# A change to a kernel

A Trainium2 kernel in raw Bass. Each change is traced through the code before it is run; then its result is given, and at the end why.

## The inputs

From the reference program:

~~~python
D_MODEL = 1024
BATCH = 1
SEQ = 512
DEPTH = 1
DEC_BATCH = 8
DEC_SEQ = 16
PAST_LEN = 512
CHUNK = 64
Q_BLOCK = 128
HEAD_DIM = 64
A_HEADS = 8
A_KV_HEADS = 2
A_REP = A_HEADS // A_KV_HEADS
IDX_HEADS = 4
IDX_DIM = 64
TOPK_MAX = 256
B_HEADS = 8
N_BRANCH = 2
ROPE_THETA = 10000.0
N_EXPERTS = 16
N_GROUPS = 4
EXP_PER_GROUP = N_EXPERTS // N_GROUPS
TOP_K = 2
D_EXPERT = 512
RMS_EPS = 1e-6
A_WIDTH = A_HEADS * HEAD_DIM
B_WIDTH = B_HEADS * HEAD_DIM
IN_SIZES = (A_WIDTH, A_KV_HEADS * HEAD_DIM, A_KV_HEADS * HEAD_DIM, IDX_HEADS * IDX_DIM, IDX_DIM,
            IDX_HEADS, B_WIDTH, B_WIDTH, B_WIDTH, N_BRANCH * D_MODEL)
N_IN = sum(IN_SIZES)
kernel_name = "hybrid_dsa_stickbreak_moe_stream_step"
_drawn_inputs = setup_inputs
def setup_inputs(seed: int = 0) -> dict:
    key = jax.random.key(seed)
    ks = jax.random.split(key, 24)
    def nrm(k, shape, scale):
        return jax.random.normal(k, shape, jnp.float32) * scale
    return {
        "x_prompt": nrm(ks[0], (BATCH, SEQ, D_MODEL), 1.0),
        "x_sample": nrm(ks[1], (DEC_BATCH, DEC_SEQ, D_MODEL), 1.0),
        "cache_a_k": nrm(ks[2], (DEPTH, DEC_BATCH, PAST_LEN, A_KV_HEADS, HEAD_DIM), 1.0),
        "cache_a_v": nrm(ks[3], (DEPTH, DEC_BATCH, PAST_LEN, A_KV_HEADS, HEAD_DIM), 1.0),
        "cache_idx_k": nrm(ks[4], (DEPTH, DEC_BATCH, PAST_LEN, IDX_DIM), 1.0),
        "cache_b_k": nrm(ks[5], (DEPTH, DEC_BATCH, PAST_LEN, B_HEADS, HEAD_DIM), 1.0),
        "cache_b_v": nrm(ks[6], (DEPTH, DEC_BATCH, PAST_LEN, B_HEADS, HEAD_DIM), 1.0),
        "c_prompt": nrm(ks[7], (BATCH, D_MODEL), 1.0),
        "c_sample": nrm(ks[8], (DEC_BATCH, D_MODEL), 1.0),
        "norm1_g": 1.0 + nrm(ks[9], (DEPTH, D_MODEL), 0.02),
        "norm2_g": 1.0 + nrm(ks[10], (DEPTH, D_MODEL), 0.02),
        "w_ada": nrm(ks[11], (DEPTH, D_MODEL, 6 * D_MODEL), 0.5 * D_MODEL ** -0.5),
        "b_ada": nrm(ks[12], (DEPTH, 6 * D_MODEL), 0.01),
        "w_in": nrm(ks[13], (DEPTH, D_MODEL, N_IN), D_MODEL ** -0.5),
        "qn_g": 1.0 + nrm(ks[14], (DEPTH, HEAD_DIM), 0.02),
        "kn_g": 1.0 + nrm(ks[15], (DEPTH, HEAD_DIM), 0.02),
        "w_branch_a": nrm(ks[16], (DEPTH, A_WIDTH, D_MODEL), A_WIDTH ** -0.5),
        "w_branch_b": nrm(ks[17], (DEPTH, B_WIDTH, D_MODEL), B_WIDTH ** -0.5),
        "w_out": nrm(ks[18], (DEPTH, D_MODEL, D_MODEL), D_MODEL ** -0.5),
        "w_router": nrm(ks[19], (D_MODEL, N_EXPERTS), D_MODEL ** -0.5),
        "b_router": nrm(ks[20], (N_EXPERTS,), 0.01),
        "w_exp_gate": nrm(ks[21], (DEPTH, N_EXPERTS, D_MODEL, D_EXPERT), D_MODEL ** -0.5),
        "w_exp_up": nrm(ks[22], (DEPTH, N_EXPERTS, D_MODEL, D_EXPERT), D_MODEL ** -0.5),
        "w_exp_down": nrm(ks[23], (DEPTH, N_EXPERTS, D_EXPERT, D_MODEL), D_EXPERT ** -0.5),
    }
def setup_inputs(seed=0):
    import zlib
    import numpy as np
    out = dict(_drawn_inputs(seed))
    spreads = {}
    factors = {'norm1_g': 2.948, 'qn_g': 8.0, 'kn_g': 3.014}
    for name, (base, spread) in spreads.items():
        noise = np.random.default_rng([zlib.crc32(name.encode()), seed]).standard_normal(out[name].shape)
        drawn = base * np.exp(spread * noise) if base else spread * noise
        out[name] = __import__('jax').numpy.asarray(drawn.astype(out[name].dtype))
    for name, factor in factors.items():
        out[name] = (out[name] * factor).astype(out[name].dtype)
    return out
~~~

## The kernel

This version passes the check below. Parts that the changes do not touch are left out, as marked.

~~~python
from contextlib import ExitStack
import numpy as np
import concourse.bass as bass
from concourse import mybir
F32 = mybir.dt.float32
BF16 = mybir.dt.bfloat16
I32 = mybir.dt.int32
U32 = mybir.dt.uint32
ALU = mybir.AluOpType
ACT = mybir.ActivationFunctionType
X = mybir.AxisListType.X
P = 128
D = 1024
KD = D // P
SEQ = 512
DEC_B, DEC_S, PAST = 8, 16, 512
NT = SEQ // P + DEC_B * DEC_S // P
TOK = NT * P
SMP = NT - 1
HD = 64
# ... lines 21 to 24 left out
NE, NG, EPG = 16, 4, 4
# ... lines 26 to 29 left out
EPS = 1e-6
# ... lines 31 to 34 left out
BIG = 1e30
OUT_OF_REACH = -3.0e38
# ... lines 37 to 44 stand in the diff
NSLAB = 4
O_F = NSLAB * SLAB
O_QB = O_F + 5120
O_KB = O_QB + 2560
O_VB = O_KB + 2560
O_VA = O_VB + 2560
O_OA = O_VA + 640
# ... lines 52 to 58 stand in the diff
O_ST = O_MB + 960
O_TMP = O_ST + 180
N_TMP = 9830
MEM = O_TMP + N_TMP
def host_constants():
    i = np.arange(P)
    ident = np.eye(P, dtype=np.float32)
    neg_tri = -(i[:, None] >= i[None, :]).astype(np.float32)
    neg_ones = -np.ones((P, P), np.float32)
    own = (i[:, None] // DEC_S) == (i[None, :] // DEC_S)
    own_batch = np.where(own, 0.0, OUT_OF_REACH).astype(np.float32)
    cf = np.zeros((P, NCF), np.float32)
# ... lines 71 to 86 stand in the diff
    cb[:, 256:384] = np.where((i[None, :] // CHUNK) <= (i[:, None] // CHUNK), 0.0, -BIG)
    cb[:, 384:512] = (i[:, None] < i[None, :])
# ... lines 89 to 104 left out
def build(nc, a, o, scratch):
    ctx = ExitStack()
    with ctx:
        def sem(name):
            return ctx.enter_context(nc.semaphore(name))
        mem = ctx.enter_context(nc.sbuf_tensor("mem", [P, MEM], F32))
        ps = ctx.enter_context(nc.psum_tensor("ps", [P, 8 * 512], F32))
        def view(at, n, pat=None, **dims):
            v = mem[:, at:at + n]
            return v if pat is None else v.rearrange(pat, **dims)
        def bview(at, n, pat=None, **dims):
# ... lines 116 to 123 left out
        slab_no = {s: n for n, s in enumerate(slabs)}
# ... lines 125 to 140 left out
        ident = view(O_CF, 128)
        neg_tri = view(O_CF + 128, 128)
        neg_ones = view(O_CF + 256, 128)
# ... lines 144 to 155 stand in the diff
        before_b = bview(O_CB + 192, 128)
        ones_b = bview(O_CB + 256, 128)
# ... lines 158 to 162 left out
        st = O_ST
# ... lines 164 to 212 left out
        sg = [[view(O_TMP + 7168 + 640 * i + 320 * j, 320) for j in range(2)] for i in range(2)]
        gb = [[view(O_TMP + 8448 + 640 * i + 320 * j, 320) for j in range(2)] for i in range(2)]
# ... lines 215 to 226 stand in the diff
            R4[name] = view(rt + 20 * n, 20, "p (t g) -> p t g", t=NT)
        rt += 160
# ... lines 229 to 237 left out
        den = view(rt + 40, 5); rden = view(rt + 45, 5)
        ew = [view(rt + 50 + 5 * i, 5) for i in range(2)]
# ... lines 240 to 268 stand in the diff
            return ps[:, 512 * i:512 * i + n]
        xp = a["x_prompt"].rearrange("b s d -> (b s) d")
# ... lines 271 to 276 stand in the diff
        rows2["y"] = (o[0].rearrange("b s d -> (b s) d"), o[1].rearrange("b s d -> (b s) d"))
        def out_rows(name, t):
# ... lines 279 to 282 left out
        def slab_moves(s, n):
# ... lines 284 to 302 left out
            if s[0] in ("ak", "av"):
                v = f.rearrange("p (b c n) -> p b c n", b=DEC_B, c=4)
                src = a["cache_a_k" if s[0] == "ak" else "cache_a_v"][0].rearrange("b (c p) h d -> b p c (h d)", p=P)
# ... lines 306 to 419 left out
        def result(eng, key):
            eng.wait_ge(full[place[key][0]], nfull[key])
            return bank(place[key][0])
# ... lines 423 to 432 left out
        m9_st, kb_st, h2_st = ((m9_st0, m9_st1), (kb_st0, kb_st1),
                                      (h2_st0, h2_st1))
        ro_st = (ro_st0, ro_st1)
        act_did, dve_did, pool_did = sem("act_did"), sem("dve_did"), sem("pool_did")
        (s9_ready, s9T_ready, m9_raw, m9_ready, h_sums, h_ready, sq_ready, ss10_ready,
         rms10_ready, ro_ready, qibd_ready, relu_used, kbt_ready, vb_ready, mask_ready) = (
            sem(n) for n in "s9_ready s9T_ready m9_raw m9_ready h_sums h_ready sq_ready ss10_ready "
                            "rms10_ready ro_ready qibd_ready relu_used "
                            " kbt_ready vb_ready mask_ready".split())
        (qabd_ready, nmax_ready, exp_ready, prob_ready, pT_act, pT_dve, av_done) = (
            sem(n) for n in " qabd_ready nmax_ready exp_ready prob_ready pT_act pT_dve av_done".split())
        (qbbd_ready, z_full, l_ready, sp_ready, cum_full, att_ready, kcT_act, kcT_dve, bv_done, ob_ready, ob_full,
         zq_full, zq_ready) = (
            sem(n) for n in "qbbd_ready z_full l_ready sp_ready cum_full att_ready kcT_act kcT_dve bv_done ob_ready "
                            "ob_full zq_full zq_ready".split())
        (sg_ready, gb_ready, merged, merge_read, x1_ready, sum2_ready, h2_ready, h2T_ready, e_in, e_out,
         sel_ready, jobs_ready, slots_ready, wo_done) = (
# ... lines 450 to 462 stand in the diff
        class Own:
            def __init__(self, eng, s):
# ... lines 465 to 468 left out
            def settle(self):
                self.eng.wait_ge(self.s, self.n)
        def bcast(v, shape, axis):
            return v.unsqueeze(axis).broadcast_to(shape)
# ... lines 473 to 487 left out
        def _(sp):
# ... lines 489 to 491 left out
            for j in range(4):
                q = slice(32 * j, 32 * j + 32)
                for dst, src, n in ((b9, a["b_ada"], 12), (g9[:, 0:2, :], a["norm1_g"], 2), (g9[:, 2:4, :], a["norm2_g"], 2)):
                    row = src.rearrange("a (i j n) -> a j i n", i=n, j=4)[:, j]
                    sp.dma_start(dst[q], row.broadcast_to([32, n, P])).then_inc(bg_ld, 16)
            for n, s in enumerate(slabs):
                if n >= NSLAB:
                    sp.wait_ge(slab_used, n - NSLAB + 1)
                for dst, src in slab_moves(s, n):
                    sp.dma_start(dst, src).then_inc(slab_ld[n % NSLAB], 16)
                if n == NSLAB - 1:
                    sp.dma_start(xt[:, 0:SMP, :], xp.rearrange("(t p) n -> p t n", p=P)).then_inc(x_ld, 16)
                    sp.dma_start(xt[:, SMP, :], xs).then_inc(x_ld, 16)
                    ada_rows(sp, 0, 4, m9_first_st)
                    sp.wait_ge(m9_first_st, 64)
                    spread(sp, bc1, 0, 2048, bc1_ld, bc1_prompt_ld)
                if n == NSLAB:
                    sp.dma_start(view(O_CB, NCB // 2), a["const_b"]).then_inc(cb_ld, 16)
                if s == ("brb",):
                    sp.wait_ge(bv_done, NB)
# ... lines 512 to 539 stand in the diff
            for t in range(NT):
                sp.wait_ge(e_out, 100 + t + 1)
                sp.dma_start(out_rows("y", t), yc[t]).then_inc(out_st, 16)
            sp.wait_ge(out_st, 16 * NT)
        @block.gpsimd
        def _(pool):
# ... lines 546 to 548 left out
            for i, n in enumerate(("qn_g", "kn_g")):
                lo, hi = (0, AH) if i == 0 else (AH, AH + AKV)
                for h in range(lo, hi):
                    pool.dma_start(gains[:, h, :], a[n].broadcast_to([P, HD])).then_inc(rot_ld, 16)
# ... lines 553 to 590 left out
            for i in range(16):
                m, h = i // 2, i % 2
                pool.wait_ge(gb_ready, i + 1)
                g.tensor_tensor(mergedT[:, m, 320 * h:320 * h + 320], gb[i % 2][0], gb[i % 2][1],
                                ALU.add).then_inc(merged, 1)
# ... lines 596 to 633 stand in the diff
            pool.wait_ge(ro_st[1], 64)
# ... lines 635 to 637 left out
        def _(act):
# ... lines 639 to 827 left out
            for t in range(NT + 2):
                if t < NT:
# ... lines 830 to 832 left out
                    s.activation(rstd2[:, t:t + 1], ssum2[:, t:t + 1], ACT.Sqrt, scale=1.0 / D, bias=eps).then_inc(sum2_ready, 1)
                if t >= 2:
# ... lines 835 to 837 left out
                    for h in range(2):
# ... lines 839 to 841 left out
                        act.sem_inc(free[place[("h2T", u, h)][0]], 1)
# ... lines 843 to 878 stand in the diff
        @block.vector
        def _(dve):
            own = Own(dve, dve_did)
            v = nc.vector
            def step(ins):
                own(ins)
                own.settle()
# ... lines 886 to 910 left out
            for t in range(NT):
                x_ = tok[:, t, 0:960].rearrange("p (h d) -> p h d", d=HD)
# ... lines 913 to 934 left out
            for h in range(IH):
                for par in range(2):
                    src = featT[HD * (h % 2):HD * (h % 2) + HD, 5 + h // 2, SEQ:TOK].rearrange(
# ... lines 938 to 986 left out
            for r_ in range(REP):
                for g in range(AKV):
                    dst = qa_bd[HD * g:HD * g + HD, :, HD * g + DEC_S * r_:HD * g + DEC_S * r_ + DEC_S]
                    src = featT[HD * g:HD * g + HD, r_, SEQ:TOK].rearrange("p (b q) -> p b q", b=DEC_B)
# ... lines 991 to 1110 left out
                    dve.sem_inc(free[place[("wo", t, n)][0]], 1)
# ... lines 1112 to 1127 left out
                read(("lg", t), v.tensor_copy(R3["lg"][:, t, :], r[:, 0:NE]))
# ... lines 1129 to 1136 left out
            lg, aff, bi, ing, bm, oh1, oh2, pr, sb, t1, t2 = (R3[k] for k in "lg aff bi ing bm oh1 oh2 pr sb t1 t2".split())
# ... lines 1138 to 1141 left out
            dve.sem_inc(e_in, 1)
            dve.wait_ge(e_out, 100)
# ... lines 1144 to 1150 stand in the diff
            own(v.tensor_tensor(R4["q"], b4[:, :, :, 0], b4[:, :, :, 1], ALU.min))
            own(v.tensor_tensor(R4["r"], b4[:, :, :, 2], b4[:, :, :, 3], ALU.max))
# ... lines 1153 to 1179 left out
            own(v.tensor_tensor(sel_b, oh1, oh2, ALU.add))
            own.settle()
# ... lines 1182 to 1191 stand in the diff
                own(v.tensor_copy(dst[:, 0:d], src[:, 0:d]))
                own(v.tensor_tensor(dst[:, d:NE], src[:, d:NE], src[:, 0:NE - d], ALU.add))
# ... lines 1194 to 1231 stand in the diff
                step(v.tensor_reduce(aw[i], t2, X, ALU.add))
            step(v.tensor_tensor(den, aw[0], aw[1], ALU.add))
# ... lines 1234 to 1278 stand in the diff
                step(v.scalar_tensor_tensor(c, y2[t][:, 1, :], ew[1][:, t:t + 1], y2[t][:, 0, :], ALU.mult, ALU.add))
                step(v.tensor_tensor(c, c, g2[t == SMP], ALU.mult))
                v.tensor_tensor(c, c, x1[:, t, :], ALU.add).then_inc(e_out, 1)
        @block.tensor
        def _(pe):
            mm, tr = nc.tensor.matmul, nc.tensor.transpose
            def slab_wait(s):
                n = slab_no[s]
                pe.wait_ge(slab_ld[n % NSLAB], landed[n])
# ... lines 1288 to 1292 left out
            def turn4(dst, blocks):
                for k, b in enumerate(blocks):
                    last = tr(dst[:, P * k:P * k + P], b, ident)
                return last
# ... lines 1297 to 1406 left out
            def scores(i):
# ... lines 1408 to 1410 left out
                if i < BH:
                    hs = slice(HD * (i % 2), HD * (i % 2) + HD)
                    for c in (0, 1, 3, 2):
                        at, w = zcol[c], SEQ - P * c
# ... lines 1415 to 1427 left out
            def cumulate(i):
                z, e = zreg(i), (ebuf_p if i < BH else ebuf_s)[i % 2]
                pe.wait_ge(sp_ready, i + 1)
                if i < BH:
                    for c in range(4):
                        at, w = zcol[c], SEQ - P * c
                        last = mm(z[:, at:at + w], neg_tri, e[:, at:at + w], start=False, stop=True, skip_group_check=True)
                        for c2 in range(c + 1, 4):
                            w2 = SEQ - P * c2
                            last = mm(z[:, at + w - w2:at + w], neg_ones, e[:, zcol[c2]:zcol[c2] + w2], start=False, stop=True,
                                      skip_group_check=True)
# ... lines 1439 to 1522 left out
            def values(u):
# ... lines 1524 to 1534 left out
                else:
                    for c in range(NC_KEYS + 1):
                        w = cav[:, un[1], c, :] if c < NC_KEYS else va[:, SMP, :]
                        last = mm(b[:, 0:P], w, probT[u % 2][:, c, :], start=(c == 0), stop=(c == NC_KEYS),
                                  skip_group_check=True)
# ... lines 1540 to 1560 left out
            def pair_scores(i):
# ... lines 1562 to 1566 left out
                for lo, w in ((0, PAST), (PAST, P)):
                    for j in range(NPAIR):
                        keys = kbT[:, j, SEQ:TOK] if lo else kcT[i % 2][:, j, :]
                        last = mm(zreg(i)[32 * j:32 * j + 32, lo:lo + w], qb_bd[:, b_, j, :], keys, start=True, stop=True,
                                  skip_group_check=True)
# ... lines 1572 to 1630 left out
            for t in range(NT + 3):
# ... lines 1632 to 1639 left out
                if t == NT - 1:
                    result(pe, ("wo", NT - 1, 1))
# ... lines 1642 to 1648 stand in the diff
            mm(b[:, 0:NT * NE], before_b, sel_b, start=True, stop=False, skip_group_check=True)
            for t in range(NT - 1):
# ... lines 1651 to 1657 left out
            filled("cnt", last)
# ... lines 1659 to 1718 stand in the diff
def _out_shapes():
# ... lines 1720 to 1724 left out
def kernel(**inputs):
# ... lines 1726 to 1731 left out
    for name, arr in given.items():
        arrays[f"in_{name}"] = arr
        a[name] = nc.dram_tensor(f"in_{name}", arr.shape, mybir.dt.from_np(arr.dtype), kind="ExternalInput").ap()
# ... lines 1735 to 1741 stand in the diff
~~~

## The check

Each version is built for the chip and then run in the instruction-level simulator with its race detector on. The run must end, and the outputs must be finite and agree with the reference within bounds. A version can fail by a data race, a semaphore race, a deadlock, NaN or inf, wrong values, a read of memory that it has not written, or a refusal by the build. The simulator fills memory that was never written with NaN and refuses most reads of bytes that still belong to an earlier tile.

## Change 1, to the kernel above

~~~diff
--- before.py
+++ after.py
@@ -37,8 +37,9 @@
 TAKEN = -3.39e38
 TAKEN_BELOW = -3.2e38
 COL = dict(qa=0, kvq=512, kiwi=1024, qb=1092, kb=1604, vb=2116, gl=2628)
-JOBS = 26
-PAIRS = JOBS // 2
+UNIT = 64
+UNITS = NE + 2 * TOK // UNIT
+HALF = D // 2
 NCOND = 1 + DEC_B
 EXP_LN_SET = 6
 SLAB = 4096
@@ -52,7 +53,7 @@
 O_OB = O_OA + 2560
 O_H = O_OB + 2560
 O_CF = O_H + 5120
-NCF = 5 * 128 + 16 + 16 + 3 * JOBS + 4 * NT + 2
+NCF = 5 * 128 + 16 + 16 + 3 * UNITS + 4 * NT + 3
 O_CB = O_CF + NCF
 NCB = 5 * 128 + 2 * 8 * 128
 O_MB = O_CB + NCB // 2
@@ -71,16 +72,17 @@
     cf[:, 0:512] = np.concatenate([ident, neg_tri, neg_ones, own_batch], 1)
     cf[:, 512:528] = np.arange(16)
     cf[:, 528:544] = np.arange(16) // EPG
-    cf[:, 544:544 + JOBS] = np.arange(JOBS)
-    cf[:, 544 + JOBS] = EPS
-    c = 545 + JOBS
+    cf[:, 544:544 + UNITS] = np.arange(UNITS)
+    cf[:, 544 + UNITS] = EPS
+    c = 545 + UNITS
     token = np.repeat(np.arange(TOK).reshape(NT, P).T, 2, axis=1)
-    cf[:, c:c + 2 * NT] = token
-    cf[:, c + 2 * NT:c + 4 * NT] = 2 * token + np.tile([0, 1], NT)
+    cf[:, c:c + 2 * NT] = 2 * token
+    cf[:, c + 2 * NT:c + 4 * NT] = 4 * token + 2 * np.tile([0, 1], NT)
     c += 4 * NT
-    cf[:, c:c + JOBS] = P * (1 + np.arange(JOBS))
-    cf[:, c + JOBS:c + 2 * JOBS] = 2 * TOK + P * np.arange(JOBS) + i[:, None]
-    cf[:, c + 2 * JOBS:c + 2 * JOBS + P] = np.arange(P)
+    cf[:, c:c + UNITS] = UNIT * (1 + np.arange(UNITS))
+    cf[:, c + UNITS:c + 2 * UNITS] = 2 * (2 * TOK + UNIT * np.arange(UNITS) + i[:, None] % UNIT)
+    cf[:, c + 2 * UNITS:c + 2 * UNITS + P] = np.arange(P) % UNIT
+    cf[:, c + 2 * UNITS + P] = i // UNIT
     cb = np.zeros((P, NCB), np.float32)
     cb[:, 0:128] = ident
     cb[:, 128:256] = np.where(i[:, None] < i[None, :], 0.0, -BIG)
@@ -144,12 +146,13 @@
         own_batch = view(O_CF + 384, 128)
         iota_e = view(O_CF + 512, 16)
         group_e = view(O_CF + 528, 16)
-        iota_j = view(O_CF + 544, JOBS)
-        eps = view(O_CF + 544 + JOBS, 1)
-        at = O_CF + 545 + JOBS
+        iota_j = view(O_CF + 544, UNITS)
+        eps = view(O_CF + 544 + UNITS, 1)
+        at = O_CF + 545 + UNITS
         entry_token, entry_row = view(at, 2 * NT), view(at + 2 * NT, 2 * NT)
-        job_end, empty_row = view(at + 4 * NT, JOBS), view(at + 4 * NT + JOBS, JOBS)
-        iota_p = view(at + 4 * NT + 2 * JOBS, P)
+        job_end, empty_row = view(at + 4 * NT, UNITS), view(at + 4 * NT + UNITS, UNITS)
+        iota_p = view(at + 4 * NT + 2 * UNITS, P)
+        row_half = view(at + 4 * NT + 2 * UNITS + P, 1)
         ident_b = bview(O_CB, 128)
         later_b = bview(O_CB + 64, 128)
         chunk_b = bview(O_CB + 128, 128)
@@ -215,12 +218,12 @@
         h2 = [view(O_TMP + 7168 + 1024 * i, 1024) for i in range(2)]
         wr = view(O_OB, 128, "p (k n) -> p k n", k=KD)
         sq_junk = view(O_OB + 128, 1024)
-        h2T = [view(24576 + 1024 * i, 1024, "p (k t) -> p k t", k=KD) for i in range(2)]
+        h2T = [view(29824 + 1024 * i, 1024, "p (k t) -> p k t", k=KD) for i in range(2)]
         rt = O_TMP + 4096
         R3 = {}
         for n, name in enumerate("lg aff bi ing bm oh1 oh2 pr sb t1 t2".split()):
             R3[name] = view(rt + 80 * n, 80, "p (t e) -> p t e", t=NT)
-        R3["lg"] = view(O_OB + 1152, 80, "p (t e) -> p t e", t=NT)
+        R3["lg"] = view(34816, 80, "p (t e) -> p t e", t=NT)
         rt += 880
         R4 = {}
         for n, name in enumerate("p q r s m1 u v m2".split()):
@@ -240,29 +243,29 @@
         slotf = view(rt + 60, 10, "p (t i) -> p t i", t=NT)
         entry_job, entry_pos = view(rt + 70, 10), view(rt + 250, 10)
         at_pos = view(O_TMP, 10 * P, "p (c q) -> p c q", q=P)
-        in_job = view(O_TMP + 6144, 10 * 3 * JOBS, "p (c a j) -> p c a j", a=3, j=JOBS)
-        dest = view(O_TMP + 1280, JOBS)
-        cnt = view(rt + 80, 16); nt = [view(rt + 96 + 16 * i, 16) for i in range(2)]
+        in_job = view(O_TMP + 7168 - 30 * UNITS, 10 * 3 * UNITS, "p (c a j) -> p c a j", a=3, j=UNITS)
+        dest = view(O_TMP + 1280, UNITS)
+        cnt = view(rt + 80, 16); nt = view(rt + 96, 16)
         ends = [view(rt + 128 + 16 * i, 16) for i in range(2)]; base = view(rt + 160, 16)
-        ejf = view(rt + 176, JOBS); eji = view(rt + 202, JOBS).bitcast(I32)
-        prf = view(rt + 228, PAIRS); prs = view(rt + 241, 1); pri = view(rt + 242, 1).bitcast(I32)
-        idj = [view(rt + 244 + i, 1).bitcast(U32) for i in range(2)]
-        idd = [view(rt + 246 + i, 1).bitcast(U32) for i in range(2)]
         brb = view(rt + 274, 16)
         sel_b = bview(rt + 290, 80, "p (t e) -> p t e", t=NT)
-        cmp = view(rt + 330, JOBS * NE, "p (j e) -> p j e", j=JOBS)
-        ids = view(rt + 330 + JOBS * NE, 2 * (JOBS + 2), "p (j a) -> p j a", a=2).bitcast(U32)
-        assert rt + 330 + JOBS * NE + 2 * (JOBS + 2) <= O_TMP + 6144
-        mw_at = [n % NSLAB for n in (slab_no[("bra",)], slab_no[("brb",)], slab_no[("wo", 0)], slab_no[("wo", 1)])] + [4, 5]
-        mw = [view(i * SLAB, SLAB) for i in mw_at]
-        o_x = 24576
-        hx = [view(o_x + 1024 * i, 1024) for i in range(2)]
-        hxT = [view(o_x + 2048 + 1024 * i, 1024, "p (k t) -> p k t", k=KD) for i in range(2)]
-        sil = [view(o_x + 4096 + 512 * i, 512) for i in range(2)]
-        hid = [view(o_x + 5120 + 512 * i, 512) for i in range(2)]
-        hidT = [view(o_x + 6144 + 512 * i, 512, "p (k t) -> p k t", k=4) for i in range(2)]
-        yj = [view(o_x + 7168 + 1024 * i, 1024) for i in range(2)]
-        assert o_x + 9216 <= O_H
+        found = view(rt + 330, 2 * NT * UNITS, "p (c j) -> p c j", j=UNITS)
+        over = view(rt + 330, NE * 9, "p (e k) -> p e k", k=9)
+        assert rt + 330 + 2 * NT * UNITS <= O_TMP + 7168 - 30 * UNITS
+        ids = view(st, 2 * (UNITS + TOK // UNIT + 2), "p (j a) -> p j a", a=2).bitcast(U32)
+        unit_n = view(st + 96, NE).bitcast(I32)
+        unit_0 = view(st + 112, NE).bitcast(I32)
+        idx_in, idx_out = (view(st + 128 + i, 1).bitcast(U32) for i in range(2))
+        mw_at = [SLAB * (slab_no[("bra",)] % NSLAB), SLAB * (slab_no[("brb",)] % NSLAB), O_QB, O_QB + SLAB,
+                 SLAB * (slab_no[("wo", 0)] % NSLAB), SLAB * (slab_no[("wo", 1)] % NSLAB), O_F, O_QB + 2 * SLAB, O_TMP + N_TMP - SLAB]
+        assert O_QB + 3 * SLAB <= 33792 and rt + 330 <= O_TMP + N_TMP - SLAB
+        mw = [view(i, SLAB) for i in mw_at]
+        hx = view(O_TMP, HALF)
+        hxT = view(O_TMP + 512, HALF, "p (c r) -> p c r", r=P)
+        sil = [view(O_TMP + 1024 + 128 * i, 128) for i in range(2)]
+        hid = [view(O_TMP + 1280 + 128 * i, 128) for i in range(2)]
+        hidT = [view(O_TMP + 1536 + 128 * i, 128) for i in range(2)]
+        yj = view(33792, HALF)
         y2 = [view(2048 * t, 2048, "p (i n) -> p i n", i=2) for t in range(NT)]
         yc = [view(2048 * NT + 1024 * t, 1024) for t in range(NT)]
         def bank(i, n=512):
@@ -271,6 +274,7 @@
         xs = a["x_sample"].rearrange("b s d -> (b s) d")
         w_in, w_ada = a["w_in"][0], a["w_ada"][0]
         modd, h2d, yd = scratch
+        h2_halves, y_halves = (r.rearrange("r (h n) -> (r h) n", h=2) for r in (h2d, yd))
         rows2 = {n: (o[i].rearrange("l b s h d -> (l b s) (h d)"), o[j].rearrange("l b s h d -> (l b s) (h d)"))
                  for n, i, j in (("ak", 2, 7), ("av", 3, 8), ("bk", 5, 10), ("bv", 6, 11))}
         rows2["ix"] = (o[4].rearrange("l b s d -> (l b s) d"), o[9].rearrange("l b s d -> (l b s) d"))
@@ -450,13 +454,14 @@
             sem(n) for n in "sg_ready gb_ready merged merge_read x1_ready sum2_ready h2_ready h2T_ready e_in "
                             "e_out sel_ready jobs_ready slots_ready wo_done".split())
         gx_ld = [sem(f"gate_half_loaded{g}") for g in range(2)]
-        mw_ld = [sem(f"mw_ld{i}") for i in range(6)]
-        mw_free = [sem(f"mw_free{i}") for i in range(6)]
-        (idj_ready, hx_ld, hx_free, xT_full, xT_act, xT_dve, gate_full, up_full, sil_done, hid_done, hT_full,
-         hidT_done, down_full, y_act, y_dve, y_st) = (
-            [sem(f"{n}{i}") for i in range(2)] for n in
-            "idj_ready hx_ld hx_free xT_full xT_act xT_dve gate_full up_full sil_done hid_done hidT_full "
-            "hidT_done down_full y_act y_dve y_st".split())
+        w_ld = [sem(f"expert_part_loaded{i}") for i in range(9)]
+        gate_used, up_used, down_used = sem("gate_used"), sem("up_used"), sem("down_used")
+        wr_ld, brb_ld = sem("wr_ld"), sem("brb_ld")
+        idx_in_ready, idx_out_ready, hx_ld, x_full, hxT_ready = (
+            sem(n) for n in "idx_in_ready idx_out_ready hx_ld x_full hxT_ready".split())
+        gate_full, up_full, sil_done, hid_done, hT_full, hidT_done = (
+            [sem(f"{n}{i}") for i in range(2)] for n in "gate_full up_full sil_done hid_done hT_full hidT_done".split())
+        down_full, yj_ready, y_st = (sem(n) for n in "down_full yj_ready y_st".split())
         held = {e: sem(f"held_{e}") for e in ("act", "dve", "pe", "pool")}
         a_half, y_all = sem("a_half"), sem("y_all")
         y_ld = [sem(f"y_loaded{t}") for t in range(NT)]
@@ -512,28 +517,28 @@
                     sp.wait_ge(rows_st, 160)
                     for g in range(2):
                         sp.dma_start(gx[g], by_k(w_in, COL["gl"] + D * g + 512, 512)).then_inc(gx_ld[g], 16)
-            def expert_part(k, e):
-                w = k % 3
-                src = a[("w_exp_gate", "w_exp_up", "w_exp_down")[w]][0, e].rearrange("a (k p) n -> p (a k) n", p=P)
-                sp.dma_start(mw[k].rearrange("p (k n) -> p k n", k=4 if w == 2 else KD), src).then_inc(mw_ld[k], 16)
+            def expert_part(e, w):
+                k = 3 * (e % 3) + w
+                src = a[("w_exp_gate", "w_exp_up", "w_exp_down")[w]][0, e].rearrange("(k p) n -> p k n", p=P)
+                sp.dma_start(mw[k].rearrange("p (k n) -> p k n", k=4 if w == 2 else KD), src).then_inc(w_ld[k], 16)
             sp.wait_ge(merge_read, 1)
-            for k in range(3):
-                if k == 2:
-                    sp.wait_ge(wo_done, 1)
-                expert_part(k, slice(0, 1))
-            sp.wait_ge(jobs_ready, 1)
-            for p in range(2):
-                sp.wait_ge(hx_ld[p], 16)
-            e = nc.sync.value_load(eji[0:1, 1:2], min_val=0, max_val=NE - 1)
-            for k in range(3, 6):
-                expert_part(k, bass.ds(e, 1))
-            pairs = nc.sync.value_load(pri[0:1, 0:1], min_val=NE // 2, max_val=PAIRS)
-            with sp.Fori(1, pairs) as i:
-                for p in range(2):
-                    e = nc.sync.value_load(eji[0:1, bass.ds(2 * i + p, 1)], min_val=0, max_val=NE - 1)
-                    for k in range(3 * p, 3 * p + 3):
-                        sp.wait_ge(mw_free[k], i)
-                        expert_part(k, bass.ds(e, 1))
+            for w in range(3):
+                expert_part(0, w)
+            expert_part(1, 0)
+            sp.wait_ge(wo_done, 1)
+            expert_part(1, 1)
+            expert_part(1, 2)
+            expert_part(2, 0)
+            sp.wait_ge(e_in, 1)
+            expert_part(2, 1)
+            sp.wait_ge(slots_ready, 1)
+            sp.wait_ge(h2_st[0], 48)
+            sp.wait_ge(h2_st[1], 32)
+            expert_part(2, 2)
+            for e in range(3, NE):
+                for w, part_used in enumerate((gate_used, up_used, down_used)):
+                    sp.wait_ge(part_used, e - 2)
+                    expert_part(e, w)
             sp.wait_ge(y_all, 1)
             for t in range(NT):
                 sp.dma_start(y2[t], yd[2 * P * t:2 * P * t + 2 * P, :].rearrange("(p i) n -> p i n", i=2)).then_inc(y_ld[t], 16)
@@ -596,38 +601,41 @@
             pool.wait_ge(merge_read, 1)
             pool.dma_start(x1[:, 0:SMP, :], xp.rearrange("(t p) n -> p t n", p=P)).then_inc(x1_ld, 16)
             pool.dma_start(x1[:, SMP, :], xs).then_inc(x1_ld, 16)
-            pool.dma_start(wr, a["w_router"].rearrange("(k p) n -> p k n", k=KD)).then_inc(y_st[1], 16)
+            pool.dma_start(wr, a["w_router"].rearrange("(k p) n -> p k n", k=KD)).then_inc(wr_ld, 16)
             for t in range(NT):
                 pool.wait_ge(h2_ready, t + 1)
                 pool.dma_start(h2d[P * t:P * t + P, :], h2[t % 2]).then_inc(h2_st[t % 2], 16)
             pool.wait_ge(h2_ready, NT)
             spread(pool, g2, 5120, 1024, g2_ld)
-            pool.dma_start(brb, a["b_router"].unsqueeze(0).broadcast_to([P, NE])).then_inc(y_st[0], 16)
+            pool.dma_start(brb, a["b_router"].unsqueeze(0).broadcast_to([P, NE])).then_inc(y_st, 16)
             pool.wait_ge(slots_ready, 1)
             pool.wait_ge(h2_st[0], 48)
             pool.wait_ge(h2_st[1], 32)
             def hold(sm, v):
                 pool.wait_ge(sm, v)
                 pool.sem_inc(held["pool"], 1)
-            for p in range(2):
-                pool.indirect_dma_start(hx[p], None, h2d,
-                                        bass.IndirectOffsetOnAxis(ap=ids[:, p, 0:1], axis=0)).then_inc(hx_ld[p], 16)
-            pool.wait_ge(jobs_ready, 1)
-            pairs = g.value_load(pri[0:1, 0:1], min_val=NE // 2, max_val=PAIRS)
-            with pool.Fori(0, pairs) as i:
-                for p in range(2):
-                    hold(hx_free[p], i + 1)
-                    hold(idj_ready[p], i + 1)
-                    pool.indirect_dma_start(hx[p], None, h2d,
-                                            bass.IndirectOffsetOnAxis(ap=idj[p], axis=0)).then_inc(hx_ld[p], 16)
-                for p in range(2):
-                    hold(y_act[p], i + 2)
-                    hold(y_dve[p], 2 * i + 3)
-                    pool.indirect_dma_start(yd, bass.IndirectOffsetOnAxis(ap=idd[p], axis=0),
-                                            yj[p], None).then_inc(y_st[p], 16)
-            for p in range(2):
-                hold(y_st[p], pairs * 16 + 16)
-                hold(hx_ld[p], pairs * 16 + 16)
+            def gather(u, n):
+                g.tensor_copy(idx_in, ids[:, u, 0:1].rearrange("p j a -> p (j a)")).then_inc(idx_in_ready, 1)
+                hold(idx_in_ready, n)
+                pool.indirect_dma_start(hx, None, h2_halves,
+                                        bass.IndirectOffsetOnAxis(ap=idx_in, axis=0)).then_inc(hx_ld, 16)
+            gather(slice(0, 1), 1)
+            pool.wait_ge(x_full, 1)
+            gather(slice(1, 2), 2)
+            for e in range(NE):
+                n = g.value_load(unit_n[0:1, e:e + 1], min_val=1, max_val=TOK // UNIT)
+                at = g.value_load(unit_0[0:1, e:e + 1], min_val=0, max_val=UNITS - 1)
+                with pool.Fori(0, n) as i:
+                    u = at + i
+                    hold(x_full, u + 2)
+                    gather(bass.ds(u + 2, 1), u + 3)
+                    hold(yj_ready, u + 1)
+                    g.tensor_copy(idx_out, ids[:, bass.ds(u, 1), 1:2].rearrange("p j a -> p (j a)")).then_inc(idx_out_ready, 1)
+                    hold(idx_out_ready, u + 1)
+                    pool.indirect_dma_start(y_halves, bass.IndirectOffsetOnAxis(ap=idx_out, axis=0), yj,
+                                            None).then_inc(y_st, 16)
+            hold(y_st, (at + n) * 16 + 16)
+            hold(hx_ld, (at + n) * 16 + 32)
             pool.sem_inc(y_all, 1)
             pool.wait_ge(rows_st, 160)
             pool.wait_ge(ro_st[0], 96)
@@ -843,36 +851,24 @@
                     act.sem_inc(h2T_ready, 1)
             act.wait_ge(e_in, 1)
             s.activation(R3["aff"], R3["lg"], ACT.Exp).then_inc(e_out, 100)
-            for p in range(2):
-                act.sem_inc(y_act[p], 1)
-            act.wait_ge(jobs_ready, 1)
-            act.wait_ge(xT_full[0], 1)
-            act.sem_inc(hx_free[0], 1)
-            s.activation(hxT[0][:, 0:4, :], bank(0).rearrange("p (k q) -> p k q", k=4), ACT.Copy).then_inc(xT_act[0], 1)
-            pairs = s.value_load(pri[0:1, 0:1], min_val=NE // 2, max_val=PAIRS)
-            with act.Fori(0, pairs) as i:
-                def hold(sm, v):
-                    act.wait_ge(sm, v)
-                    act.sem_inc(held["act"], 1)
-                def seen(sm, v, now_free):
-                    act.wait_ge(sm, v)
-                    act.sem_inc(now_free, 1)
-                def turn_x(p, n):
-                    seen(xT_full[p], n, hx_free[p])
-                    s.activation(hxT[p][:, 0:4, :], bank(0).rearrange("p (k q) -> p k q", k=4), ACT.Copy).then_inc(xT_act[p], 1)
-                def silu(p):
-                    seen(gate_full[p], i + 1, mw_free[3 * p])
-                    s.activation(sil[p], bank(2), ACT.Silu).then_inc(sil_done[p], 1)
-                def down(p):
-                    seen(down_full[p], i + 1, mw_free[3 * p + 2])
-                    hold(y_st[p], i * 16 + 16)
-                    s.activation(yj[p][:, 0:512], bank((5, 7)[p]), ACT.Copy).then_inc(y_act[p], 1)
-                silu(0)
-                turn_x(1, i + 1)
-                silu(1)
-                down(0)
-                turn_x(0, i + 2)
-                down(1)
+            def hold(sm, val):
+                act.wait_ge(sm, val)
+                act.sem_inc(held["act"], 1)
+            for e in range(NE):
+                if e == 0:
+                    act.wait_ge(jobs_ready, 1)
+                n = s.value_load(unit_n[0:1, e:e + 1], min_val=1, max_val=TOK // UNIT)
+                at = s.value_load(unit_0[0:1, e:e + 1], min_val=0, max_val=UNITS - 1)
+                with act.Fori(0, n) as i:
+                    u = at + i
+                    for c in range(2):
+                        hold(gate_full[c], u + 1)
+                        s.activation(sil[c], bank(1 + 2 * c, 128), ACT.Silu).then_inc(sil_done[c], 1)
+                    hold(down_full, u + 1)
+                    hold(y_st, u * 16 + 16)
+                    s.activation(yj, bank(7), ACT.Copy).then_inc(yj_ready, 1)
+                act.sem_inc(gate_used, 1)
+                act.sem_inc(down_used, 1)
             for t in range(NT):
                 act.wait_ge(y_ld[t], 16)
                 s.activation(y2[t][:, 0, :], y2[t][:, 0, :], ACT.Copy, scale=ew[0][:, t:t + 1]).then_inc(a_half, 1)
@@ -1144,7 +1140,7 @@
             step(v.tensor_reduce(rsm, aff, X, ALU.add))
             step(v.reciprocal(rrc, rsm))
             step(v.tensor_tensor(aff, aff, bcast(rrc, full3, 2), ALU.mult))
-            dve.wait_ge(y_st[0], 16)
+            dve.wait_ge(y_st, 16)
             step(v.tensor_tensor(bi, aff, bcast(brb, full3, 1), ALU.add))
             b4 = bi.rearrange("p t (g e) -> p t g e", e=EPG)
             own(v.tensor_tensor(R4["p"], b4[:, :, :, 0], b4[:, :, :, 1], ALU.max))
@@ -1182,10 +1178,11 @@
             dve.sem_inc(sel_ready, 1)
             r = result(dve, "cnt")
             step(v.tensor_copy(cnt, r[:, 0:NE]))
-            step(v.memset(nt[0], 1.0))
-            for k in range(1, NT):
-                step(v.scalar_tensor_tensor(nt[k % 2], cnt, float(P * k), nt[(k - 1) % 2], ALU.is_gt, ALU.add))
-            njobs = nt[(NT - 1) % 2]
+            wide = [P, NE, 9]
+            step(v.tensor_tensor(over, bcast(job_end[:, 0:9], wide, 1), bcast(cnt, wide, 2), ALU.is_lt))
+            step(v.tensor_reduce(nt, over, X, ALU.add))
+            step(v.tensor_scalar(nt, nt, 1.0, None, ALU.add))
+            njobs = nt
             step(v.tensor_copy(ends[0], njobs))
             for k, d in enumerate((1, 2, 4, 8)):
                 src, dst = ends[k % 2], ends[(k + 1) % 2]
@@ -1194,38 +1191,33 @@
                 own.settle()
             end = ends[0]
             step(v.tensor_tensor(base, end, njobs, ALU.subtract))
-            step(v.tensor_scalar(base, base, float(P), None, ALU.mult))
+            own(v.tensor_copy(unit_n, njobs))
+            own(v.tensor_copy(unit_0, base))
+            own.settle()
+            dve.sem_inc(jobs_ready, 1)
+            step(v.tensor_scalar(base, base, float(UNIT), None, ALU.mult))
             r = result(dve, "pre")
             step(v.tensor_tensor(sb, r[:, 0:NT * NE].rearrange("p (t e) -> p t e", t=NT), bcast(base, full3, 1), ALU.add))
             for i, oh in enumerate((oh1, oh2)):
                 step(v.tensor_tensor(t2, sb, oh, ALU.mult))
                 step(v.tensor_reduce(slotf[:, :, i], t2, X, ALU.add))
-            entries, wide = slotf.rearrange("p t i -> p (t i)"), [P, 2 * NT, JOBS]
-            found = cmp.rearrange("p j e -> p (j e)")[:, 0:2 * NT * JOBS].rearrange("p (c j) -> p c j", j=JOBS)
+            entries, wide = slotf.rearrange("p t i -> p (t i)"), [P, 2 * NT, UNITS]
             step(v.tensor_tensor(found, bcast(job_end, wide, 1), bcast(entries, wide, 2), ALU.is_le))
             step(v.tensor_reduce(entry_job, found, X, ALU.add))
-            own(v.scalar_tensor_tensor(entry_pos, entry_job, -float(P), entries, ALU.mult, ALU.add))
+            own(v.scalar_tensor_tensor(entry_pos, entry_job, -float(UNIT), entries, ALU.mult, ALU.add))
             step(v.tensor_tensor(in_job[:, :, 2, :], bcast(iota_j, wide, 1), bcast(entry_job, wide, 2), ALU.is_equal))
             own(v.tensor_tensor(in_job[:, :, 0, :], in_job[:, :, 2, :], bcast(entry_token, wide, 2), ALU.mult))
             own(v.tensor_tensor(in_job[:, :, 1, :], in_job[:, :, 2, :], bcast(entry_row, wide, 2), ALU.mult))
             own(v.tensor_tensor(at_pos, bcast(iota_p, [P, 2 * NT, P], 1), bcast(entry_pos, [P, 2 * NT, P], 2), ALU.is_equal))
             own.settle()
             dve.sem_inc(entries_ready, 1)
-            step(v.tensor_tensor(cmp, bcast(end, [P, JOBS, NE], 1), bcast(iota_j, [P, JOBS, NE], 2), ALU.is_le))
-            step(v.tensor_reduce(ejf, cmp, X, ALU.add))
-            step(v.tensor_scalar(ejf, ejf, float(NE - 1), None, ALU.min))
-            own(v.tensor_copy(eji, ejf))
-            step(v.tensor_scalar(prf, iota_j.rearrange("p (j a) -> p j a", a=2)[:, :, 0], end[:, NE - 1:NE], None, ALU.is_lt))
-            step(v.tensor_reduce(prs, prf, X, ALU.add))
-            step(v.tensor_copy(pri, prs))
-            dve.sem_inc(jobs_ready, 1)
-            r = result(dve, "slots")[:, 0:3 * JOBS].rearrange("p (a j) -> p a j", a=3)
-            own(v.memset(ids[:, JOBS:JOBS + 2, :], 0))
-            own(v.tensor_copy(ids[:, 0:JOBS, 0], r[:, 0, :]))
+            r = result(dve, "slots")[:, 0:3 * UNITS].rearrange("p (a j) -> p a j", a=3)
+            own(v.memset(ids[:, UNITS:UNITS + 2, :], 0))
+            own(v.tensor_scalar(ids[:, 0:UNITS, 0], r[:, 0, :], row_half, None, ALU.add))
             step(v.tensor_tensor(dest, r[:, 2, :], empty_row, ALU.mult))
             step(v.tensor_tensor(dest, r[:, 1, :], dest, ALU.subtract))
             step(v.tensor_tensor(dest, dest, empty_row, ALU.add))
-            step(v.tensor_copy(ids[:, 0:JOBS, 1], dest))
+            step(v.tensor_scalar(ids[:, 0:UNITS, 1], dest, row_half, None, ALU.add))
             dve.sem_inc(slots_ready, 1)
             for i, oh in enumerate((oh1, oh2)):
                 step(v.tensor_tensor(t2, aff, oh, ALU.mult))
@@ -1234,45 +1226,27 @@
             step(v.reciprocal(rden, den))
             for i in range(2):
                 step(v.tensor_tensor(ew[i], aw[i], rden, ALU.mult))
-            for p in range(2):
-                dve.sem_inc(y_dve[p], 1)
-            dve.wait_ge(xT_full[0], 1)
-            v.tensor_copy(hxT[0][:, 4:8, :], bank(1).rearrange("p (k q) -> p k q", k=4)).then_inc(xT_dve[0], 1)
-            pairs = v.value_load(pri[0:1, 0:1], min_val=NE // 2, max_val=PAIRS)
-            with dve.Fori(0, pairs) as i:
-                def hold(sm, val):
-                    dve.wait_ge(sm, val)
-                    dve.sem_inc(held["dve"], 1)
-                def turn_x(p, n):
-                    hold(xT_full[p], n)
-                    v.tensor_copy(hxT[p][:, 4:8, :], bank(1).rearrange("p (k q) -> p k q", k=4)).then_inc(xT_dve[p], 1)
-                def hidden(p):
-                    hold(sil_done[p], i + 1)
-                    dve.wait_ge(up_full[p], i + 1)
-                    dve.sem_inc(mw_free[3 * p + 1], 1)
-                    v.tensor_tensor(hid[p], sil[p], bank(3), ALU.mult).then_inc(hid_done[p], 1)
-                def turn_h(p):
-                    hold(hT_full[p], i + 1)
-                    v.tensor_copy(hidT[p], bank(4).rearrange("p (k q) -> p k q", k=4)).then_inc(hidT_done[p], 1)
-                def down(p):
-                    hold(down_full[p], i + 1)
-                    hold(y_st[p], i * 16 + 16)
-                    v.tensor_copy(idd[p], ids[:, bass.ds(2 * i + p, 1), 1:2].rearrange("p j a -> p (j a)")).then_inc(y_dve[p], 1)
-                    v.tensor_copy(yj[p][:, 512:1024], bank((6, 3)[p])).then_inc(y_dve[p], 1)
-                def next_ids(p):
-                    hold(hx_ld[p], i * 16 + 16)
-                    nxt = ids[:, bass.ds(2 * i + (2 + p), 1), 0:1].rearrange("p j a -> p (j a)")
-                    v.tensor_copy(idj[p], nxt).then_inc(idj_ready[p], 1)
-                next_ids(0)
-                turn_x(1, i + 1)
-                next_ids(1)
-                hidden(0)
-                turn_h(0)
-                hidden(1)
-                down(0)
-                turn_h(1)
-                turn_x(0, i + 2)
-                down(1)
+            def hold(sm, val):
+                dve.wait_ge(sm, val)
+                dve.sem_inc(held["dve"], 1)
+            def turn_x():
+                v.tensor_copy(hxT, bank(0).rearrange("p (c r) -> p c r", c=4)).then_inc(hxT_ready, 1)
+            dve.wait_ge(x_full, 1)
+            turn_x()
+            for e in range(NE):
+                n = v.value_load(unit_n[0:1, e:e + 1], min_val=1, max_val=TOK // UNIT)
+                at = v.value_load(unit_0[0:1, e:e + 1], min_val=0, max_val=UNITS - 1)
+                with dve.Fori(0, n) as i:
+                    u = at + i
+                    for c in range(2):
+                        hold(sil_done[c], u + 1)
+                        hold(up_full[c], u + 1)
+                        v.tensor_tensor(hid[c], sil[c], bank(2 + 2 * c, 128), ALU.mult).then_inc(hid_done[c], 1)
+                        hold(hT_full[c], u + 1)
+                        v.tensor_copy(hidT[c], bank(5)[:, P * c:P * c + P]).then_inc(hidT_done[c], 1)
+                    hold(x_full, u + 2)
+                    turn_x()
+                dve.sem_inc(up_used, 1)
             for t in range(NT):
                 dve.wait_ge(a_half, t + 1)
                 c = yc[t]
@@ -1642,7 +1616,7 @@
                     pe.sem_inc(wo_done, 1)
                 if t >= 3:
                     if t == 3:
-                        pe.wait_ge(y_st[1], 16)
+                        pe.wait_ge(wr_ld, 16)
                     router_logits(t - 3)
             pe.wait_ge(sel_ready, 1)
             b = may_fill("pre")
@@ -1659,60 +1633,58 @@
             pe.wait_ge(entries_ready, 1)
             b = may_fill("slots")
             for c in range(2 * NT):
-                last = mm(b[:, 0:3 * JOBS], at_pos[:, c, :], in_job[:, c].rearrange("p a j -> p (a j)"),
+                last = mm(b[:, 0:3 * UNITS], at_pos[:, c, :], in_job[:, c].rearrange("p a j -> p (a j)"),
                           start=(c == 0), stop=(c == 2 * NT - 1))
             filled("slots", last)
             pe.wait_ge(slots_ready, 1)
             pe.wait_ge(jobs_ready, 1)
-            pairs = nc.tensor.value_load(pri[0:1, 0:1], min_val=NE // 2, max_val=PAIRS)
-            pe.wait_ge(hx_ld[0], 16)
-            turn4(bank(0), [hx[0][:, P * k:P * k + P] for k in range(4)])
-            turn4(bank(1), [hx[0][:, P * k:P * k + P] for k in range(4, 8)]).then_inc(xT_full[0], 1)
-            with pe.Fori(0, pairs) as i:
-                def hold(sm, v):
-                    pe.wait_ge(sm, v)
-                    pe.sem_inc(held["pe"], 1)
-                def turn_x(p, n):
-                    hold(hx_ld[p], n * 16)
-                    turn4(bank(0), [hx[p][:, P * k:P * k + P] for k in range(4)])
-                    turn4(bank(1), [hx[p][:, P * k:P * k + P] for k in range(4, 8)]).then_inc(xT_full[p], 1)
-                def project(p, w, b, done):
-                    hold(mw_ld[3 * p + w], i * 16 + 16)
-                    wk = mw[3 * p + w].rearrange("p (k n) -> p k n", k=KD)
-                    for k in range(KD):
-                        last = mm(bank(b), hxT[p][:, k, :], wk[:, k, :], start=(k == 0), stop=(k == KD - 1))
-                    last.then_inc(done, 1)
-                def gate(p):
-                    hold(xT_act[p], i + 1)
-                    hold(xT_dve[p], i + 1)
-                    if p:
-                        hold(sil_done[0], i + 1)
-                    project(p, 0, 2, gate_full[p])
-                def turn_h(p):
-                    hold(hid_done[p], i + 1)
-                    turn4(bank(4), [hid[p][:, P * k:P * k + P] for k in range(4)]).then_inc(hT_full[p], 1)
-                def down(p):
-                    hold(hidT_done[p], i + 1)
-                    hold(mw_ld[3 * p + 2], i * 16 + 16)
-                    hold(y_act[p], i + 1)
-                    if p == 0:
-                        hold(y_dve[0], 2 * i + 1)
-                    wk = mw[3 * p + 2].rearrange("p (k n) -> p k n", k=4)
+            def hold(sm, val):
+                pe.wait_ge(sm, val)
+                pe.sem_inc(held["pe"], 1)
+            def turn_x():
+                turn4(bank(0), [hx[:, P * c:P * c + P] for c in range(4)]).then_inc(x_full, 1)
+            def project(w, b, c, done):
+                for k in range(KD):
+                    x_ = hxT[:, k % 4, UNIT * (k // 4):UNIT * (k // 4) + UNIT]
                     for h in range(2):
-                        for k in range(4):
-                            last = mm(bank(((5, 6), (7, 3))[p][h]), hidT[p][:, k, :], wk[:, k, 512 * h:512 * h + 512], start=(k == 0), stop=(k == 3))
-                    last.then_inc(down_full[p], 1)
-                gate(0)
-                turn_x(1, i + 1)
-                hold(y_dve[1], 2 * i + 1)
-                project(0, 1, 3, up_full[0])
-                gate(1)
-                turn_h(0)
-                project(1, 1, 3, up_full[1])
-                down(0)
-                turn_h(1)
-                turn_x(0, i + 2)
-                down(1)
+                        last = mm(b[UNIT * h:UNIT * h + UNIT, 0:P], x_, w[:, k, 256 * h + P * c:256 * h + P * c + P],
+                                  start=(k == 0), stop=(k == KD - 1), skip_group_check=True)
+                last.then_inc(done, 1)
+            def turn_h(c):
+                tr(bank(5)[:, P * c:P * c + P], hid[c], ident).then_inc(hT_full[c], 1)
+            def down(w, c):
+                for h in range(2):
+                    for n in range(2):
+                        last = mm(bank(7)[UNIT * n:UNIT * n + UNIT, :], hidT[c][:, UNIT * h:UNIT * h + UNIT],
+                                  w[:, 2 * h + c, 512 * n:512 * n + 512], start=(c == 0 and h == 0), stop=(c == 1 and h == 1),
+                                  skip_group_check=True)
+                return last
+            pe.wait_ge(hx_ld, 16)
+            turn_x()
+            for e in range(NE):
+                n = nc.tensor.value_load(unit_n[0:1, e:e + 1], min_val=1, max_val=TOK // UNIT)
+                at = nc.tensor.value_load(unit_0[0:1, e:e + 1], min_val=0, max_val=UNITS - 1)
+                part = [mw[3 * (e % 3) + w].rearrange("p (k n) -> p k n", k=4 if w == 2 else KD) for w in range(3)]
+                for w in range(2):
+                    pe.wait_ge(w_ld[3 * (e % 3) + w], 16 * (e // 3 + 1))
+                with pe.Fori(0, n) as i:
+                    u = at + i
+                    hold(hxT_ready, u + 1)
+                    project(part[0], bank(1), 0, gate_full[0])
+                    project(part[1], bank(2), 0, up_full[0])
+                    project(part[0], bank(3), 1, gate_full[1])
+                    hold(hid_done[0], u + 1)
+                    turn_h(0)
+                    project(part[1], bank(4), 1, up_full[1])
+                    hold(hidT_done[0], u + 1)
+                    pe.wait_ge(w_ld[3 * (e % 3) + 2], 16 * (e // 3 + 1))
+                    down(part[2], 0)
+                    hold(hid_done[1], u + 1)
+                    turn_h(1)
+                    hold(hx_ld, u * 16 + 32)
+                    turn_x()
+                    hold(hidT_done[1], u + 1)
+                    down(part[2], 1).then_inc(down_full, 1)
 _INS = ["x_prompt", "x_sample", "cache_a_k", "cache_a_v", "cache_idx_k", "cache_b_k", "cache_b_v", "c_prompt", "c_sample",
         "norm1_g", "norm2_g", "w_ada", "b_ada", "w_in", "qn_g", "kn_g", "w_branch_a", "w_branch_b", "w_out", "w_router",
         "b_router", "w_exp_gate", "w_exp_up", "w_exp_down"]
@@ -1735,7 +1707,7 @@
     shapes = _out_shapes()
     outs = [nc.dram_tensor(f"out_{i}", s, F32, kind="ExternalOutput").ap() for i, s in enumerate(shapes)]
     scratch = (nc.dram_tensor("mod_rows", (NCOND, 6 * D), F32).ap(), nc.dram_tensor("h2_rows", (TOK, D), F32).ap(),
-               nc.dram_tensor("expert_rows", (2 * TOK + JOBS * P, D), F32).ap())
+               nc.dram_tensor("expert_rows", (2 * TOK + UNITS * UNIT, D), F32).ap())
     build(nc, a, outs, scratch)
     r = run_bass_kernel_spmd(nc, [arrays], core_ids=[0])
     return tuple(r.results[0][f"out_{i}"] for i in range(len(shapes)))
~~~

### Trace

**Step 1. Inventory.**
- Constants: `UNIT`=64, `UNITS`=16+1280/64=36, `HALF`=512; `NCF` is recomputed, and `cf` gains doubled indices and `row_half`.
- Views: `h2T` moves to 29824 and `lg` to 34816; `in_job` and `ids` are re-placed; `found` is now a view of its own; new `over`, `unit_n`, `unit_0`, `idx_in`, `idx_out`; nine weight parts `mw`; single `hx`, `hxT`, `yj`; pairs `sil`, `hid`, `hidT`.
- DRAM: `h2_halves` and `y_halves` are half-row views.
- Semaphores: `w_ld[9]`, `gate_used`, `up_used`, `down_used`, `wr_ld`, `idx_*`, `x_full`, `hxT_ready`, `yj_ready`, `y_st`. `brb_ld` is unused.
- SP: static expert loads, three slots deep. Pool: gather and scatter per unit. ACT, DVE, PE: sixteen dynamic loops over `unit_n[e]`.
- DVE routing: `over`, `nt`, `unit_n`, `unit_0`, new `ids`.
- PE: banks 0 (x), 1 to 4 (gate/up), 5 (hidden transpose), 7 (down).

**Step 2. Constants and space.** The last `cf` column is 545+36+20+72+128=801, and `NCF`=640+32+108+20+3=803. Offsets: O_QB 21504, O_OA 29824, O_OB 32384, O_H 34944, O_CF 40064, O_CB 40867, O_MB 42211, O_ST 43351-180=43171, O_TMP 43351, MEM 53181 words. That is 212724 bytes; the limit is about 208 KiB, about 212,800. It fits, about 100 bytes under. The asserts give 33792<=33792, and with rt=O_TMP+5336, 5666<=5734 and 6026<=6088.

**Step 3. Counts of units.** `over` counts 64k<cnt for k=1..9, then adds 1: cnt 0→1, 64→1, 65→2, 640→10. That matches `max_val=TOK // UNIT`. The sum is at most 36. `unit_0` is copied from `base` and settled before `base` is multiplied by 64. The four-step scan ends in `ends[0]`.

**Step 4. Indices.** `iota_p` is q%64, so rows q and q+64 both receive an entry. `ids[...,0]`=2·token+half selects a half-row of `h2d`. Output is 4·token+2i+half, hence `yd` row 2·token+i. Empty positions map to 2(1280+64j+q%64)+half, at most 7167, inside 2·(1280+2304)=7168 half-rows, all distinct. The largest gather is u+2=37, and `memset` fills 36 and 37. Static bound: 35+9+2=46 of 48 slots. The index values are far below 2^24, so the float path is exact.

**Step 5. Arithmetic layout.** `hx` partition 64·half+r. After four transposes, feature block k lies in `hxT[:, k%4, 64*(k//4):...]`, which is what `project` reads. The output in partitions 64h..64h+63 holds features 256h+128c. `hidT[c][:, 64h:64h+64]` therefore pairs with weight block 2h+c, which is what `down` reads. Bank 7 holds output half n in partitions 64n, matching `row_half`.

**Step 6. Accumulation.** Do the two start flags in one bank clear each other? In `project`, h=0 covers quadrants 0-1 and h=1 covers 2-3; the Trainium skill's PSUM page gives clearing per bank × quadrant. In `down`, start holds only for c=0,h=0, once per n; c=1 later adds in the same quadrants. No other group touches bank 7 between. Outputs are at most 512 columns and start at partition 0 or 64.

**Step 7. Gather chain.** First trip: gather 0 gives `hx_ld` 16, PE transposes, `x_full`=1, gather 1 gives 32. Unit 0: PE waits 32, x_full=2; Pool waits 2 and issues gather 2. Unit u: PE waits 16u+32, Pool waits u+2. At the last unit U-1 there are U+2 gathers, and the final wait is 16U+32. `idx_in` is overwritten only after `x_full`, which follows the preceding gather's full count. `hx` is refilled only after its transposes.

**Step 8. Scatter chain.** The `brb` load gives `y_st` 16. ACT waits 16u+16, so scatter u-1 has landed before `yj` is rewritten. Pool waits `yj_ready` u+1, so `idx_out` is likewise free. Final: 16U+16. No increment can satisfy another wait early, since only one scatter is in flight.

**Step 9. Loop buffers.** Banks 1 and 2: PE waited `hid_done[0]`, which follows silu and multiply. Banks 3 and 4: `hid_done[1]`. Bank 0: `hxT_ready` u+1 precedes the next transposes. Bank 5: turn 1 follows `hidT_done[0]`; the next turn 0 follows `hidT_done[1]`. `hxT` is rewritten after `x_full` u+2, signalled by transposes later than all eight projections' matmuls on PE; matmuls finish in program order. `hid` waits `hT_full`. `sil[0]` is overwritten only after the next gate, which comes after `hid_done[0]`.

**Step 10. Bank 7.** The removed `hold(y_act[p], ...)` leaves no direct wait before `down(part[2], 0)` of unit u+1. Can it overtake ACT's copy of unit u? That `down` waits `hidT_done[0]`=u+2, through `hid_done[0]`, through `sil_done[0]`=u+2, which comes from a Silu behind the copy on ACT. The skill's PSUM page calls the ScalarE queue strict FIFO. The Silu's completion, two further DVE operations and a PE transpose lie between, so the copy's read precedes. It rests on in-order ACT completion, the thinnest edge here.

**Step 11. Liveness.** Unit u: PE gate0, up0, gate1, turn_h0, up1, down0, turn_h1, turn_x, down1. DVE hid0, hidT0, hid1, hidT1, x. ACT silu0, silu1, copy. Each wait has its producer earlier in the others' orders. Pool's gather u+2 does not precede anything unit u needs. SP's expert e waits for e-2 uses, that is expert e-3 finished; PE waits 16(e//3+1), matching a third use at e=6..8 of 48. The use signals come after holds on PE completion (`gate_full[1]`, `up_full[1]`, `down_full`).

**Step 12. Reused memory.** Part 7 (29696..33792) covers `h2T`, `wr` and `sq_junk`; it waits `e_in`, after all logits. `lg` at 34816 and `yj` at 33792..34304 are outside. Part 8 (O_TMP+5734..9830) covers `found`'s tail, `in_job` and `h2`; it waits `slots_ready` and both `h2_st` totals. `hx` overlies `at_pos`, whose matmuls precede `slots_ready`. Parts 4, 5, 6 wait `wo_done`; parts 0 to 3 wait `merge_read`. The places of `mergedT`, `g1` and `g2`, and other tenants of `st`, are left out, so those overlaps are not decided.

**Step 13. Register loads.** Pool drops `jobs_ready`, yet `slots_ready` is signalled later by the same DVE program, after settled writes. DVE reads its own settled values; ACT and PE wait. Thirty-two loads per engine need registers; no printed line limits them.

**Step 14. Weighing.** No fault survived. The riskiest new access is PE's write to bank 7 over ACT's read, closed by `hold(hidT_done[0], u + 1)` through `sil_done[0]` behind the copy. Remaining risk lies in unseen layouts and the narrow space. The forecast is a pass.

Verdict before the run: it passes the check (chance of passing: 77 in 100).

### Result

The version passed the check. It also gave the right result on a Trainium2 chip.

## Why change 1 passed

A near version failed with a data race:

~~~text
PsumBankConflict: PSUM bank conflict (core 0): Activation READ(ps) and the earlier DVE READ(ps) both use PSUM bank 0, partitions 0-31, and nothing orders them: the earlier instruction is DVE instruction #668 and engine Activation is only synchronized with DVE instructions through #659.
Prior Instruction I-5316 : DVE TensorCopy wait:S[x_full]>=1 out=[dt.float32@mem_set+44119:[[53181, 128], [1, 256]]] in=[dt.float32@ps_set+256:[[4096, 128], [1, 256]]]  update:S[x_dve]++1
[cut]
~~~

From that version to this one (the hunks that bear on the fault; 4 others are left out):

~~~diff
--- before.py
+++ after.py
@@ -856,9 +855,7 @@
                 act.wait_ge(sm, val)
                 act.sem_inc(held["act"], 1)
-            def turn_x():
-                s.activation(hxT[:, 0:2, :], bank(0)[:, 0:2 * P].rearrange("p (c r) -> p c r", c=2), ACT.Copy).then_inc(x_act, 1)
-            act.wait_ge(x_full, 1)
-            turn_x()
             for e in range(NE):
+                if e == 0:
+                    act.wait_ge(jobs_ready, 1)
                 n = s.value_load(unit_n[0:1, e:e + 1], min_val=1, max_val=TOK // UNIT)
                 at = s.value_load(unit_0[0:1, e:e + 1], min_val=0, max_val=UNITS - 1)
@@ -868,10 +865,9 @@
                         hold(gate_full[c], u + 1)
                         s.activation(sil[c], bank(1 + 2 * c, 128), ACT.Silu).then_inc(sil_done[c], 1)
-                    hold(x_full, u + 2)
-                    turn_x()
                     hold(down_full, u + 1)
                     hold(y_st, u * 16 + 16)
-                    s.activation(yj[:, 0:256], bank(7)[:, 0:256], ACT.Copy).then_inc(y_act, 1)
+                    s.activation(yj, bank(7), ACT.Copy).then_inc(yj_ready, 1)
                 act.sem_inc(gate_used, 1)
+                act.sem_inc(down_used, 1)
             for t in range(NT):
                 act.wait_ge(y_ld[t], 16)
@@ -1235,5 +1231,5 @@
                 dve.sem_inc(held["dve"], 1)
             def turn_x():
-                v.tensor_copy(hxT[:, 2:4, :], bank(0)[:, 2 * P:4 * P].rearrange("p (c r) -> p c r", c=2)).then_inc(x_dve, 1)
+                v.tensor_copy(hxT, bank(0).rearrange("p (c r) -> p c r", c=4)).then_inc(hxT_ready, 1)
             dve.wait_ge(x_full, 1)
             turn_x()
@@ -1248,12 +1244,8 @@
                         v.tensor_tensor(hid[c], sil[c], bank(2 + 2 * c, 128), ALU.mult).then_inc(hid_done[c], 1)
                         hold(hT_full[c], u + 1)
-                        v.tensor_copy(hidT[c], bank(5 + c, 128)).then_inc(hidT_done[c], 1)
+                        v.tensor_copy(hidT[c], bank(5)[:, P * c:P * c + P]).then_inc(hidT_done[c], 1)
                     hold(x_full, u + 2)
                     turn_x()
-                    hold(down_full, u + 1)
-                    hold(y_st, u * 16 + 16)
-                    v.tensor_copy(yj[:, 256:512], bank(7)[:, 256:512]).then_inc(y_dve, 1)
                 dve.sem_inc(up_used, 1)
-                dve.sem_inc(down_used, 1)
             for t in range(NT):
                 dve.wait_ge(a_half, t + 1)
~~~

The easiest place to break was the evacuation of a PSUM bank by two engines at once. In the near version, ACT copied columns 0 to 255 of `bank(0)` and DVE copied `bank(0)[:, 2 * P:4 * P]`, both released by `x_full`. The message names that DVE copy: input `ps_set+256`, output 44119 = 43351 + 512 + 256, which is `hxT[:, 2:4, :]`, waiting `x_full` >= 1. It does not number the Activation read; that is likely ACT's own `turn_x` after the same wait. Disjoint columns do not help. The message states the rule, and the Trainium skill's PSUM page agrees: two engines on one bank and quadrant conflict, even when both read.

Here only DVE empties bank 0, with `v.tensor_copy(hxT, bank(0).rearrange("p (c r) -> p c r", c=4))`, and PE waits one semaphore, `hxT_ready`. Bank 7 was split the same way between `y_act` and `y_dve`, likely the next conflict (not run). Now only ACT reads it, with `s.activation(yj, bank(7), ACT.Copy)`. In the expert loops banks 1 and 3 belong to ACT and banks 2, 4 and 5 to DVE. PE refills each of them only after that reader's result has been signalled.

The trace in hindsight. Step 9, with step 10 for bank 7, decided it by ordering PE's refills after the readers. No step asked whether ACT and DVE read one bank together, the danger that the message shows; the single reader per bank is visible only indirectly.

Step 9 is false in "all eight projections' matmuls": `project` is called four times per unit, each with 8 × 2 = 16 matmuls, 64 in all. The order claimed still holds.

Step 12 left undecided the places of `mergedT`, `g1`, `g2` and other tenants of `st`; step 13 left the register count undecided. The build and the passing run show no fault from either for these inputs, and the chip run gave right values.

To carry over. When a change splits or merges the emptying of a PSUM bank, list every engine that touches each bank and quadrant, reads included, and find a wait between any two of them; disjoint columns are no protection.
